# A change to a kernel

A Trainium2 kernel in raw Bass. Each change is traced through the code before it is run; then its result is given, and at the end why.

## The inputs

From the reference program:

~~~python
D_MODEL = 1024
BATCH = 1
SEQ = 256
DEPTH = 2
CHUNK = 64
GDN_HEADS = 8
GDN_DK = 128
GDN_DV = 128
GDN_CONV = 4
GDN_QK = GDN_HEADS * GDN_DK
GDN_V = GDN_HEADS * GDN_DV
GDN_IN = 2 * GDN_QK + 2 * GDN_V + 2 * GDN_HEADS
GDN_DT_MIN = 1e-3
GDN_DT_MAX = 1e-1
S5_GROUP = 16
S5_GROUPS = D_MODEL // S5_GROUP
S5_STATE = 64
S5_DT_MIN = 1e-3
S5_DT_MAX = 1e-1
D_FF = 11 * D_MODEL // 4
N_EXPERTS = 8
TOP_K = 2
D_FF_EXPERT = D_FF // 2
N_EVEN = (DEPTH + 1) // 2
N_ODD = DEPTH // 2
ALPHA = (2 * DEPTH) ** 0.25
BETA_INIT = (8 * DEPTH) ** -0.25
LN_EPS = 1e-5
NORM_EPS = 1e-6
DEPTH_2 = 1
PLE_DIM = 256
CONV_WIDTH = D_MODEL // 2
CONV_HEADS = 8
CONV_K = 3
SGU_WIDTH = D_MODEL // 2
SGU_HEADS = 8
SGU_HEAD_DIM = SGU_WIDTH // SGU_HEADS
CHUNK_2 = 128
MIX_WIDTH = CONV_WIDTH + SGU_WIDTH
IN_PROJ_WIDTH = 3 * CONV_WIDTH + 2 * SGU_WIDTH
N_GROUPS = 4
EXPERTS_PER_GROUP = 8
TOP_K_INNER = 2
D_EXPERT = D_MODEL // 2
EPS = 1e-6
_drawn_inputs = setup_inputs
def setup_inputs(seed=0):
    out = dict(first_inputs(seed))
    for name, value in second_inputs(seed + 1).items():
        if name != "x":
            out[name + "_2"] = value
    return out
def setup_inputs(seed=0):
    import zlib
    import numpy as np
    out = dict(_drawn_inputs(seed))
    spreads = {}
    factors = {'gdn_norm_g': 2.873,
     's5_lam_re': 8.0,
     's5_b_re': 3.083,
     's5_c_re': 3.142,
     'moe_b_router': 8.0,
     'g_sgu_2': 3.185,
     'b_group_2': 6.615,
     'b_router_2': 3.582,
     'g_ple_2': 7.891}
    for name, (base, spread) in spreads.items():
        noise = np.random.default_rng([zlib.crc32(name.encode()), seed]).standard_normal(out[name].shape)
        drawn = base * np.exp(spread * noise) if base else spread * noise
        out[name] = jnp.asarray(drawn.astype(out[name].dtype))
    for name, factor in factors.items():
        out[name] = (out[name] * factor).astype(out[name].dtype)
    return out
~~~

## The kernel

This version passes the check below. Parts that the changes do not touch are left out, as marked.

~~~python
from contextlib import ExitStack
from typing import NamedTuple
import numpy as np
import concourse.bass as bass
from concourse import mybir
F32 = mybir.dt.float32
F32R = mybir.dt.float32r
I32 = mybir.dt.int32
U32 = mybir.dt.uint32
ALU = mybir.AluOpType
ACT = mybir.ActivationFunctionType
AX = mybir.AxisListType
P = 128
SEQ, D = 256, 1024
HALVES, DC = SEQ // P, D // P
HEADS, CHUNK = 8, 64
QKV = 3 * HEADS
# ... lines 18 to 33 left out
LN_EPS, NORM_EPS = 1e-5, 1e-6
UNIT = 4096
# ... lines 36 to 45 left out
        self.sem, self.n = sem, 0
# ... lines 47 to 50 left out
def program(nc, I, out, upto="all"):
    ctx = ExitStack()
    with ctx:
# ... lines 54 to 56 left out
        def sem(name):
            if name not in sems:
                sems[name] = ctx.enter_context(nc.semaphore(name))
            return sems[name]
        xres = sb("xres", [P, HALVES, D])
        consts = sb("consts", [P, 2, P])
        ident, iota = consts[:, 0, :], consts[:, 1, :]
        front = sb("front", [P, UNIT])
        early = front[:, UNIT - 16 * P:].rearrange("p (i c) -> p i c", i=16)
        (cum, negm, blk, first64, last64, before, ones, upto_t, blk32, half_mask, lvl4, lvl5,
# ... lines 67 to 72 left out
        bank = [psum[:, i, :] for i in range(8)]
# ... lines 74 to 96 left out
        conv_w = cs(QKV, TAPS)
# ... lines 98 to 101 left out
        rn = cs(HALVES, 2 * HEADS)
# ... lines 103 to 115 left out
        GX_AT = QKV * (2 * SEQ + TAPS - 1) + 2 * D
        GW_AT = GX_AT + D
        with nc.sbuf_tensor("sb_ring", [P, RING, UNIT], F32) as ring, \
                nc.sbuf_tensor("sb_xT", [P, DC, SEQ], F32) as xT, \
                nc.sbuf_tensor("sb_lnp", [P, 2, D], F32) as lnp, \
                nc.sbuf_tensor("sb_work", [P, WORK], F32) as work:
# ... lines 122 to 125 left out
        with nc.sbuf_tensor("sb_below_gw", [P, GW_AT], F32), \
                nc.sbuf_tensor("sb_gw_r", [P, 3, 2 * D], F32R) as gw_r:
# ... lines 128 to 157 left out
        with nc.sbuf_tensor("sb_spare", [P, UNIT], F32) as spare:
# ... lines 159 to 175 left out
        dve_link = Chain(sem("dve_link"))
        NLOADS = 11
        def phase(n):
            return 4 * (1 + BARRIERS.index(n))
# ... lines 180 to 182 left out
        def mm(o, lhsT, rhs, start=True, stop=True, **kw):
            return nc.tensor.matmul(o, lhsT, rhs, start=start, stop=stop, **kw)
# ... lines 185 to 250 left out
        def row_moments(v, n, h, ins):
# ... lines 252 to 255 left out
            dve_link(v, v.tensor_scalar(rtmp[:, h, :], mv[:, h, 1:2], LN_EPS if n < 4 else NORM_EPS, None, ALU.add))
            v.reciprocal(rtmp[:, h, :], rtmp[:, h, :]).then_inc(sem("var_inv"), 1)
        def rows_at(n):
            return 4 * ROWS_WRITTEN.index(n)
# ... lines 260 to 290 left out
        def turn_half(pe, n, xn, h):
            for q in range(2):
                rows = max(m for m in ROWS_WRITTEN if m <= n)
                pe.wait_ge(sem("rows_normed"), rows_at(rows) + 2 * h + (q + 1 if rows < 4 else 2))
                for c in range(4):
                    ins = pe.transpose(turn_bank(n, h, q)[:, c * P:(c + 1) * P],
                                       xn[:, h, (4 * q + c) * P:(4 * q + c + 1) * P], ident)
# ... lines 298 to 323 left out
        cw(QKV, SEQ + TAPS - 1)
        qkvT = cw(QKV, SEQ)
        zs = cw(HALVES, D)
        IDX = HALVES * HEADS
        DT = cw(IDX, P)
# ... lines 329 to 333 left out
        S = cw(HEADS, P)
        c2 = Carver(work, 0, QKV * (SEQ + TAPS - 1))
# ... lines 336 to 338 left out
        Am = vT.rearrange("p h t -> p (h t)").rearrange("p (i c) -> p i c", i=IDX)
        sq = [t.rearrange("p i c -> p (i c)").rearrange("p (h t) -> p h t", h=HEADS) for t in (Wm, gB)]
        uu, wT, vnew, o_rows = LT, Am, Tm, gB
        oT = kbB.rearrange("p i c -> p (i c)").rearrange("p (h t) -> p h t", h=HEADS)
        HD = HEADS // 2
        def grp(t, G):
            return t[:, HD * G:HD * (G + 1), :]
        def bank3(b):
            return bank[b][:, :].rearrange("p (i c) -> p i c", i=HD)
        def own(t):
            return t.rearrange("p i c -> p (i c)")[:, 0:IDX * CHUNK].rearrange("p (i c) -> p i c", i=IDX)
        DTo, LTo, Uo, Wo, gBo, kbBo, To = (own(t) for t in (DT, LT, Ut, Wm, gB, kbB, Tm))
        A_levels = [t.rearrange("p i c -> p (i c)")[:, IDX * CHUNK:].rearrange("p (i c) -> p i c", i=IDX) for t in (Wm, gB)]
        CH = (slice(0, CHUNK), slice(CHUNK, P))
        def wt_ps(G):
            b = (2, 6)[G % 2]
            return psum[:, b:b + 2, 0:HD * CHUNK].rearrange("p c (i t) -> p c i t", i=HD)
        def bank_own(b, part=0):
            return bank[b][:, HD * CHUNK * part:HD * CHUNK * (part + 1)].rearrange("p (i c) -> p i c", i=HD)
        NGRP = IDX // HD
        gxh, gxl = (s5_in_high[:, 2 * n:2 * n + 2, :].rearrange("p a d -> p (a d)").rearrange("p (k t) -> p k t", k=DC)
                    for n in range(2))
        GD_PIECES = QKV + 8
        def gd_unit(s):
            return U_QKV + s // 4
        def gd_piece(tile, s):
            w = tile[:, gd_unit(s) % RING, (s % 4) * D:(s % 4 + 1) * D]
            return w.rearrange("p (k n) -> p k n", k=DC if s < QKV else 2)
        def gd_buffer(s):
            return gw_r[:, s % 3, 0:D].rearrange("p (k n) -> p k n", k=DC if s < QKV else 2)
        def gd_high(act, s):
            if s < 3:
                act.wait_ge(sem(f"piece_loaded{s}"), 16)
            else:
                unit_ready(act, gd_unit(s))
            r = s - 3
            if 0 <= r < QKV:
                act.wait_ge(sem("qkv_ps"), r + 1)
            elif r >= QKV:
                j, i = divmod(r - QKV, 4)
                if i < 3:
                    act.wait_ge(sem("z_used"), 3 * j + i + 1)
                else:
                    act.wait_ge(sem("z_ps"), 2 * (j + 1))
            act.activation(gd_buffer(s), gd_piece(ring, s), ACT.Copy).then_inc(sem("gdn_high"), 1)
        def gd_low(v, s):
            v.wait_ge(sem("gdn_high"), 1 + s + 1)
            v.tensor_tensor(gd_piece(ring_r, s), gd_piece(ring, s), gd_buffer(s).bitcast(F32), ALU.subtract)\
# ... lines 387 to 393 stand in the diff
                for k in range(DC):
# ... lines 395 to 407 stand in the diff
        def gdn_tensor(pe):
            for c in range(QKV):
                if c >= 4:
                    pe.wait_ge(sem("conv_done"), c - 3)
                gd_split(pe, c)
                wh_, wl_, o = gd_buffer(c), gd_piece(ring_r, c), bank[c % 4][:, 0:SEQ]
                for k in range(DC):
                    mm(o, wh_[:, k, :], gxh[:, k, :], k == 0, False)
                    mm(o, wl_[:, k, :], gxh[:, k, :], False, False)
                    ins = mm(o, wh_[:, k, :], gxl[:, k, :], False, k == DC - 1)
# ... lines 418 to 425 stand in the diff
                wh_, wl_ = gd_buffer(s), gd_piece(ring_r, s)
                for h in range(HALVES):
                    o, t = bank[4 + 2 * j + h][:, :], slice(h * P, (h + 1) * P)
                    for k in range(2):
                        kk = 2 * i + k
                        mm(o, gxh[:, kk, t], wh_[:, k, :], kk == 0, False)
                        mm(o, gxl[:, kk, t], wh_[:, k, :], False, False)
                        ins = mm(o, gxh[:, kk, t], wl_[:, k, :], False, kk == DC - 1)
                    if i == 3:
# ... lines 435 to 441 stand in the diff
            pe.wait_ge(sem("gates_vector"), 3)
            g_all = g_t.rearrange("p h e -> p (h e)")
            mm(bank[3][:, 32:48], cum, g_all)
            mm(bank[3][:, 48:64], blk, g_all)
            for c, t in enumerate((first64, last64)):
                ins = mm(bank[3][:, 64 + 16 * c:80 + 16 * c], t, g_all)
            ins.then_inc(sem("gates_ps"), 1)
            for G in range(NGRP):
                h, h0 = G // 2, HD * (G % 2)
                if G < 2:
                    pe.wait_ge(sem("gates_vector"), (5, 8)[G])
                else:
                    pe.wait_ge(sem("at_done"), G - 1)
                for i in range(HD):
                    for r in CH:
                        mm(bank_own(2 + G % 2)[r, i, :], gBo[:, HD * G + i, :], cum[:, r])
                for i in range(HD):
                    for r in CH:
                        ins = mm(bank_own(2 + G % 2, 1)[r, i, :], kbBo[:, HD * G + i, :], ident[:, r])
                ins.then_inc(sem("decay_ps"), 1)
                if G == 0:
                    pe.wait_ge(sem("z_done"), 2)
                for i in range(HD):
                    for c, r in enumerate(CH):
                        kk = kT[:, h0 + i, h * P + CHUNK * c:h * P + CHUNK * (c + 1)]
                        mm(bank_own(4 + G % 2)[r, i, :], kk, kk)
                for i in range(HD):
                    for c, r in enumerate(CH):
                        t = slice(h * P + CHUNK * c, h * P + CHUNK * (c + 1))
                        ins = mm(bank_own(4 + G % 2, 1)[r, i, :], kT[:, h0 + i, t], qT[:, h0 + i, t])
                ins.then_inc(sem("kq_ps"), 1)
                if G >= 1:
                    pe.wait_ge(sem("rows_done"), G)
                for i in range(HD):
                    ins = pe.transpose(bank[0][:, i * P:(i + 1) * P], kT[:, h0 + i, h * P:(h + 1) * P], ident)
                ins.then_inc(sem("krows_ps"), 1)
                for i in range(HD):
                    ins = pe.transpose(bank[1][:, i * P:(i + 1) * P], vT[:, h0 + i, h * P:(h + 1) * P], ident)
                ins.then_inc(sem("vrows_ps"), 1)
                if G == 0:
                    pe.wait_ge(sem("gates_vector"), 2)
                z_piece(1, G)
            pe.wait_ge(sem("rows_done"), NGRP)
            pe.wait_ge(sem("at_done"), NGRP)
            for m in range(6):
                for G in range(NGRP + 1):
                    if G < NGRP:
                        g = NGRP * m + G
# ... lines 490 to 557 left out
                            ins = mm(bank[4 + b][:, i * P:(i + 1) * P], kd[rows, j, :], vnew[rows, j, :])
                        ins.then_inc(sem("ds_ps"), 1)
                if n % 2 == 1:
                    for b in range(2):
                        if h > 0:
                            pe.wait_ge(sem("o_sum"), b + 1)
                        for i in range(HD):
                            j = HEADS * h + HD * b + i
                            for rr in CH:
                                ins = mm(bank3(6 + b)[rr, i, :], DTo[rr, j, :], vnew[rr, j, :])
                        ins.then_inc(sem("oi_ps"), 1)
            def turned_out(h):
                pe.wait_ge(sem("o_gated"), h + 1)
                for G in (2 * h, 2 * h + 1):
                    for i in range(HD):
                        ins = pe.transpose(bank[G][:, i * P:(i + 1) * P], o_rows[:, HD * G + i, :], ident)
                    ins.then_inc(sem("ot_ps"), 1)
            def projected(h, j):
                unit_ready(pe, U_WOUT + j)
                pe.wait_ge(sem("ot_done"), 2 * h + 2)
                w = slot(U_WOUT + j).rearrange("p (k n) -> p k n", k=DC)
                for k in range(DC):
                    ins = mm(bank[4 + 2 * j + h][:, :], oT[:, k, h * P:(h + 1) * P], w[:, k, :], k == 0, k == DC - 1)
                ins.then_inc(sem("wout_ps"), 1)
            turned_out(0)
            projected(0, 0)
            turned_out(1)
            projected(0, 1)
            projected(1, 0)
            turn_half(pe, 0, xres, 0)
            projected(1, 1)
            awake(10, 4)
        def gdn_scalar(act):
            act.dma_start(conv_w, I["conv_w"]).then_inc(sem("first_loaded"), 16)
            act.wait_ge(sem("first_loaded"), 32)
            act.activation(gxh[:, :, :], xT[:, :, :], ACT.Copy).then_inc(sem("gdn_high"), 1)
            for s in range(3):
                gd_high(act, s)
            for c in range(QKV + 3):
                if c < QKV:
                    act.wait_ge(sem("qkv_ps"), c + 1)
                    act.activation(qkvT[:, c, :], bank[c % 4][:, 0:SEQ], ACT.Copy, scale=conv_w[:, c, TAPS - 1:TAPS])\
                       .then_inc(sem("tap_done"), 1)
                    gd_high(act, c + 3)
                if c >= 3:
                    act.wait_ge(sem("conv_done"), c - 2)
                    act.activation(qkvT[:, c - 3, :], qkvT[:, c - 3, :], ACT.Silu).then_inc(sem("silu_done"), 1)
                if 4 <= c < 2 * HEADS + 4:
# ... lines 606 to 611 stand in the diff
            act.activation(a_log, a_log, ACT.Exp).then_inc(sem("gates_act"), 1)
            gd_high(act, QKV + 3)
            act.activation(sp_a[:, :, :], sp_a[:, :, :], ACT.Ln, bias=1.0).then_inc(sem("gates_act"), 1)
            act.wait_ge(sem("gates_vector"), 2)
            act.activation(rn[:, :, :], rn[:, :, :], ACT.Sqrt).then_inc(sem("gates_act"), 1)
            def z_kept(j, h):
                act.wait_ge(sem("z_ps"), 2 * j + h + 1)
                act.activation(zs[:, h, 512 * j:512 * j + 512], bank[4 + 2 * j + h][:, :], ACT.Copy).then_inc(sem("z_done"), 1)
            gd_high(act, QKV + 4)
            gd_high(act, QKV + 5)
            for h in range(HALVES):
                z_kept(0, h)
            act.wait_ge(sem("gates_vector"), 7)
            act.activation(eg[:, :, :], gc[:, :, :], ACT.Exp).then_inc(sem("gates_act"), 1)
            act.activation(kd_s[:, :, :], kd_s[:, :, :], ACT.Exp).then_inc(sem("gates_act"), 1)
            act.activation(s_scale.rearrange("p (h c) e -> p c h e", c=2),
                           bank[3][:, 64:96].rearrange("p (c h e) -> p c h e", c=2, h=HALVES),
                           ACT.Exp).then_inc(sem("gates_act"), 1)
            gd_high(act, QKV + 6)
            def rows_scaled(G):
                h, h0 = G // 2, HD * (G % 2)
                act.wait_ge(sem("krows_ps"), G + 1)
                for dst, by in ((kd, kd_s), (kbg, kbg_s)):
                    for i in range(HD):
                        act.activation(dst[:, HD * G + i, :], bank[0][:, i * P:(i + 1) * P], ACT.Copy, scale=by[:, h, h0 + i:h0 + i + 1])
                act.wait_ge(sem("vrows_ps"), G + 1)
                for i in range(HD):
                    ins = act.activation(vb[:, HD * G + i, :], bank[1][:, i * P:(i + 1) * P], ACT.Copy, scale=beta[:, h, h0 + i:h0 + i + 1])
                ins.then_inc(sem("rows_done"), 1)
            def decayed(G):
                act.wait_ge(sem("decay_arg"), HD * (G + 1))
                act.activation(grp(DTo, G), grp(DTo, G), ACT.Exp).then_inc(sem("decay_done"), 1)
            act.wait_ge(sem("gates_vector"), 8)
            decayed(0)
            for G in range(NGRP):
                rows_scaled(G)
                if G == 0:
                    gd_high(act, QKV + 7)
                if G + 1 < NGRP:
                    decayed(G + 1)
            for g in range(6 * NGRP):
                act.wait_ge(sem("w_ps"), g + 1)
                if g >= 2 * NGRP:
                    act.wait_ge(sem("wu_ps"), g - 2 * NGRP + 1)
                act.activation(grp(Wo, g % NGRP), bank_own(g % 2), ACT.Copy).then_inc(sem("w_evac"), 1)
                if g in (2, 3):
                    z_kept(1, g - 2)
            for G in range(NGRP):
# ... lines 660 to 662 left out
            for h in range(HALVES):
                act.activation(zs[:, h, :], zs[:, h, :], ACT.Silu).then_inc(sem("z_done"), 1)
            def squared(h):
                for G in (2 * h, 2 * h + 1):
                    act.wait_ge(sem("o_sum"), G + 1)
                    act.activation(grp(Wm, G), grp(o_rows, G), ACT.Square).then_inc(sem("o_squared"), 1)
            def rooted(h):
                act.wait_ge(sem("oms_inv"), h + 1)
                act.activation(of[:, h, :], of[:, h, :], ACT.Sqrt).then_inc(sem("gates_act"), 1)
            squared(0)
            rooted(0)
            squared(1)
            for h in range(HALVES):
                for G in (2 * h, 2 * h + 1):
                    act.wait_ge(sem("ot_ps"), G + 1)
                    act.activation(oT[:, HD * (G % 2):HD * (G % 2) + HD, h * P:(h + 1) * P], bank3(G), ACT.Copy)\
                       .then_inc(sem("ot_done"), 1)
                if h == 0:
                    rooted(1)
            for h in range(HALVES):
                norm_root(act, 0, h)
                turn_half_evacuate(act, 0, None, xT_r, h)
        def gdn_vector(v):
            v.wait_ge(sem("gdn_high"), 1)
            v.tensor_tensor(gxl[:, :, :], xT[:, :, :], gxh[:, :, :].bitcast(F32), ALU.subtract).then_inc(sem("gdn_low"), 1)
            for s in range(3):
                gd_low(v, s)
            def tap(c, k):
                late = TAPS - 1 - k
                acc = qkvT[:, c, late:]
                return v.scalar_tensor_tensor(acc, bank[c % 4][:, 0:SEQ - late], conv_w[:, c, k:k + 1], acc, ALU.mult, ALU.add)
            for c in range(QKV + 2):
                if c < QKV:
                    v.wait_ge(sem("tap_done"), c + 1)
                    tap(c, 2).then_inc(sem("tap2_done"), 1)
                if 1 <= c <= QKV:
                    v.wait_ge(sem("tap2_done"), c)
                    tap(c - 1, 1).then_inc(sem("tap1_done"), 1)
                if c >= 2:
                    v.wait_ge(sem("tap1_done"), c - 1)
                    tap(c - 2, 0).then_inc(sem("conv_done"), 1)
                if c < QKV:
                    gd_low(v, c + 3)
            v.wait_ge(sem("gates_ps"), 1)
            v.wait_ge(sem("small_loaded"), 16 * NLOADS)
            dve_link(v, v.tensor_copy(ba[:, :, :], bank[6][:, 0:32].rearrange("p (h n) -> p h n", h=HALVES)))
            dve_link(v, v.tensor_tensor(sp_t[:, :, :], ba[:, :, HEADS:], bc(dt_bias, 1, HALVES), ALU.add))
            dve_link(v, v.tensor_scalar(sp_a[:, :, :], sp_t[:, :, :], -1.0, None, ALU.mult))
# ... lines 711 to 719 stand in the diff
            dve_link(v, v.reciprocal(beta[:, :, :], beta[:, :, :]))
            gd_low(v, QKV + 3)
            v.wait_ge(sem("gates_act"), 3)
            dve_link(v, v.tensor_tensor(sp_t[:, :, :], sp_t[:, :, :], sp_a[:, :, :], ALU.add))
            v.scalar_tensor_tensor(g_t[:, :, :], sp_t[:, :, :], -1.0, bc(a_log, 1, HALVES), ALU.mult, ALU.mult)\
             .then_inc(sem("gates_vector"), 1)
            v.wait_ge(sem("gates_vector"), 3)
            v.tensor_copy(gBo[:, :, :], bc(g_t.rearrange("p a b -> p (a b)"), 2, CHUNK)).then_inc(sem("gates_vector"), 1)
            v.wait_ge(sem("gates_act"), 4)
            dve_link(v, v.tensor_tensor(kb_s[:, :, :], rn[:, :, HEADS:], beta[:, :, :], ALU.mult))
# ... lines 730 to 736 stand in the diff
                            ALU.subtract).then_inc(sem("gates_vector"), 1)
            v.wait_ge(sem("gates_act"), 7)
            v.tensor_tensor(kbg_s[:, :, :], kb_s[:, :, :], eg[:, :, :], ALU.mult)
            v.tensor_tensor(kd_s[:, :, :], kd_s[:, :, :], rn[:, :, HEADS:], ALU.mult).then_inc(sem("gates_vector"), 1)
            def masked(m, G):
                if m >= 2:
                    v.wait_ge(sem("w_ps"), NGRP * (m - 2) + G + 1)
                    v.wait_ge(sem("u_done"), G + 1)
                v.wait_ge(sem("lt_done"), G + 1)
                v.tensor_tensor(grp(A_levels[m % 2], G), grp(LTo, G), bc(lvl[m], 1, HD), ALU.mult).then_inc(sem("a_done"), 1)
            for G in range(NGRP):
                h, h0 = G // 2, HD * (G % 2)
                v.wait_ge(sem("decay_ps"), G + 1)
                for i in range(HD):
                    v.scalar_tensor_tensor(DTo[:, HD * G + i, :], bank_own(2 + G % 2)[:, i, :], gc[:, h, h0 + i:h0 + i + 1],
                                           neg_own, ALU.subtract, ALU.add).then_inc(sem("decay_arg"), 1)
                if G > 0:
                    gd_low(v, QKV + 4 + G)
                v.wait_ge(sem("kq_ps"), G + 1)
                v.wait_ge(sem("decay_done"), G + 1)
                for i in range(HD):
                    ins = v.scalar_tensor_tensor(LTo[:, HD * G + i, :], bank_own(4 + G % 2)[:, i, :],
                                                 rn[:, h, HEADS + h0 + i:HEADS + h0 + i + 1], DTo[:, HD * G + i, :],
                                                 ALU.mult, ALU.mult)
                dve_link(v, ins)
                v.tensor_tensor(grp(LTo, G), grp(LTo, G), bank_own(2 + G % 2, 1), ALU.mult).then_inc(sem("lt_done"), 1)
                for i in range(HD):
                    ins = v.scalar_tensor_tensor(DTo[:, HD * G + i, :], bank_own(4 + G % 2, 1)[:, i, :],
                                                 rn[:, h, HEADS + h0 + i:HEADS + h0 + i + 1], DTo[:, HD * G + i, :],
                                                 ALU.mult, ALU.mult)
                ins.then_inc(sem("at_done"), 1)
                masked(0, G)
            v.wait_ge(sem("at_done"), NGRP)
            for G in range(NGRP):
                masked(1, G)
            for m in range(6):
                for G in range(NGRP):
                    g = NGRP * m + G
                    idb = bc(ident_own, 1, HD)
                    if m == 0:
                        v.wait_ge(sem("w_evac"), g + 1)
                        v.tensor_tensor(grp(To, G), idb, grp(Wo, G), ALU.subtract).then_inc(sem("t_done"), 1)
                        v.wait_ge(sem("a_done"), g + 1)
                        v.tensor_tensor(grp(Uo, G), idb, grp(A_levels[0], G), ALU.subtract).then_inc(sem("u_done"), 1)
                        masked(2, G)
                        continue
                    v.wait_ge(sem("wu_ps"), g - NGRP + 1)
                    if m < 5:
                        v.wait_ge(sem("t_done"), g - NGRP + 1)
                        v.tensor_tensor(grp(To, G), grp(To, G), bank_own(2 + g % 2), ALU.subtract).then_inc(sem("t_done"), 1)
                    v.wait_ge(sem("u_done"), g - NGRP + 1)
                    v.tensor_tensor(grp(Uo, G), grp(Uo, G), bank_own(4 + g % 2), ALU.subtract).then_inc(sem("u_done"), 1)
                    if m < 4:
                        masked(m + 2, G)
            for G in range(NGRP):
                v.wait_ge(sem("uu_ps"), G + 1)
                v.tensor_copy(grp(uu, G), bank3(G % 2)).then_inc(sem("uu_done"), 1)
            v.wait_ge(sem("uu_done"), NGRP)
            v.wait_ge(sem("t_done"), 5 * NGRP)
            def inverted(h):
                v.wait_ge(sem("o_squared"), 2 * h + 2)
                m, o, r = oms[:, h, :], of[:, h, :], rq_s[:, h, :]
                dve_link(v, v.tensor_reduce(m, Wm[:, HEADS * h:HEADS * (h + 1), :], AX.X, ALU.add))
                dve_link(v, v.tensor_tensor(m, m, r, ALU.mult))
                dve_link(v, v.tensor_tensor(m, m, r, ALU.mult))
                dve_link(v, v.tensor_scalar(m, m, 1.0 / P, NORM_EPS, ALU.mult, ALU.add))
                v.reciprocal(o, m).then_inc(sem("oms_inv"), 1)
# ... lines 804 to 810 stand in the diff
                ins.then_inc(sem("o_gated"), 1)
            for n in range(2 * HALVES):
                h, r = n // 2, CHUNK * (n % 2)
                rows = slice(r, r + CHUNK)
                for b in range(2):
                    j = slice(HEADS * h + HD * b, HEADS * h + HD * b + HD)
                    if n == 0:
                        v.tensor_copy(vnew[rows, j, :], uu[rows, j, :]).then_inc(sem("vnew_done"), 1)
                    else:
                        v.wait_ge(sem("ws_ps"), 2 * (n - 1) + b + 1)
                        v.tensor_tensor(vnew[rows, j, :], uu[rows, j, :], bank3(b)[rows], ALU.subtract).then_inc(sem("vnew_done"), 1)
                for b in range(2):
                    j = slice(HEADS * h + HD * b, HEADS * h + HD * b + HD)
                    if n == 0:
                        v.memset(o_rows[rows, j, :], 0.0).then_inc(sem("o1_done"), 1)
                    else:
                        v.wait_ge(sem("qs_ps"), 2 * (n - 1) + b + 1)
                        v.tensor_tensor(o_rows[rows, j, :], bank3(2 + b)[rows], bc(eg[rows, h, HD * b:HD * b + HD], 2, P),
                                        ALU.mult).then_inc(sem("o1_done"), 1)
                if n < 2 * HALVES - 1:
                    for e in range(HEADS):
                        if e % HD == 0:
                            v.wait_ge(sem("ds_ps"), 2 * n + e // HD + 1)
                        src = bank[4 + e // HD][:, (e % HD) * P:(e % HD + 1) * P]
                        if n == 0:
                            ins = v.tensor_copy(S[:, e, :], src)
                        else:
                            v.wait_ge(sem("state_done"), HEADS * (n - 1) + e + 1)
                            ins = v.scalar_tensor_tensor(S[:, e, :], S[:, e, :], s_scale[:, n, e:e + 1], src, ALU.mult, ALU.add)
                        ins.then_inc(sem("state_done"), 1)
                if n == 3:
                    gated(0)
                if n % 2 == 1:
                    v.wait_ge(sem("o1_done"), 2 * (n + 1))
                    for b in range(2):
                        j = slice(HEADS * h + HD * b, HEADS * h + HD * b + HD)
                        v.wait_ge(sem("oi_ps"), 2 * h + b + 1)
                        v.tensor_tensor(o_rows[:, j, :], o_rows[:, j, :], bank3(6 + b), ALU.add).then_inc(sem("o_sum"), 1)
                if n == 2:
                    inverted(0)
                if n == 3:
                    inverted(1)
            gated(1)
            def x_low(h):
                for q in range(2):
                    o = (slice(None), slice(4 * q, 4 * q + 4), slice(h * P, (h + 1) * P))
                    v.wait_ge(sem("xT_ready"), 2 * h + q + 1)
                    v.tensor_tensor(xl[o], bank3(2 * h + q), xT_r[o].bitcast(F32), ALU.subtract).then_inc(sem("xl_ready"), 1)
            for h in range(HALVES):
                for j in range(2):
                    if h == 1 and j == 1:
                        x_low(0)
                    v.wait_ge(sem("wout_ps"), 2 * h + j + 1)
                    xs = xres[:, h, 512 * j:512 * j + 512]
                    ins = v.scalar_tensor_tensor(xs, xs, ALPHA, bank[4 + 2 * j + h][:, :], ALU.mult, ALU.add)
                    norm_stats(v, 0, xres, h, j, ins)
# ... lines 867 to 872 stand in the diff
                z_h = zs[:, h, :].rearrange("p (e d) -> p e d", e=HEADS)
                g.tensor_tensor(z_h, z_h, bc(norm_g, 1, HEADS), ALU.mult).then_inc(sem("zg_done"), 1)
        def load_norm(eng, n):
            eng.dma_start(lnp[:, 0, :], I["ln_rows"][n, 0]).then_inc(sem("lnp_loaded"), 16)
            eng.dma_start(lnp[:, 1, :], I["ln_rows"][n, 1]).then_inc(sem("lnp_loaded"), 16)
        fw = Carver(work, 0, WORK)
        bt = fw(DC, 2 * STEP, P)
        y_at = fw.at
        y_re, y_im = ([None] * STEP for _ in range(2))
        for j in range(STEP):
            y_re[j], y_im[j] = fw(PAIRS, 32), fw(PAIRS, 32)
        s5_phase_at = fw.at
        cosT = fw(PAIRS, NSTEP)
        sinT = fw(PAIRS, NSTEP)
        assert fw.at == FFN_R_AT
        uT = fw(DC, SEQ)
        s5_hid = fw(DC, SEQ)
        rot_r, rot_i, pw_r, pw_i, decay4, pw_sq = (fw(PAIRS) for _ in range(6))
        s5_tmp_at = fw.at
        NP2 = DC * S5_STATE + PAIRS
        fp = Carver(work, s5_tmp_at, WORK)
        rho, sn, ar, ai = (fp(NP2) for _ in range(4))
        assert fp.at == K0_AT
        bbar_r, bbar_i = (work[:, WORK - (2 - i) * D:WORK - (1 - i) * D].rearrange("p (a b) -> p a b", a=PAIRS) for i in range(2))
        assert K0_AT + D <= WORK - 2 * D
        fp = Carver(work, 0, y_at)
        lam_re, lam_im, dt, lr, th, kk_, t0 = (fp(NP2) for _ in range(7))
        t1 = spare[:, 3 * D:3 * D + NP2]
        cc_ = Carver(work, s5_phase_at, s5_phase_at + 2 * PAIRS * NSTEP)
        b1_re, b1_im, m1 = cc_(PAIRS, 32), cc_(PAIRS, 32), cc_(PAIRS, 32)
        cc_ = Carver(work, y_at + 4 * D, y_at + 2 * STEP * D)
        b2_re, b2_im, br_, bi_, m2, abr, abi = (cc_(DC, S5_STATE) for _ in range(7))
        fr = Carver(ffn_r, 0, 3 * D + 2 * SEQ)
        xl = fr(DC, SEQ)
        ff_hh, ff_hl = fr(3, SEQ), fr(3, SEQ)
        ff_high = [lnp_r[:, 0, :], lnp_r[:, 1, :], k0_r[:, :]]
        ff_silu = [s5_hid[:, 6 + i, :] for i in range(2)]
        FF_ORDER = []
        for b, nch in enumerate(FF_BLOCKS * 2):
            for c in range(nch):
                FF_ORDER += [("g", b, c), ("u", b, c)] + ([("d", b, c - 2)] if c >= 2 else [])
            FF_ORDER += [("d", b, nch - 2), ("d", b, nch - 1)]
        FF_PIECES = len(FF_ORDER)
        NCH = 2 * sum(FF_BLOCKS)
        TWO_PI = 2 * np.pi
        C1 = float(np.float32(6.28125))
        C2 = float(np.float32(TWO_PI - C1))
        C2 = float(np.frombuffer((np.frombuffer(np.float32(C2).tobytes(), np.uint32) & 0xFFFFF000).tobytes(), np.float32)[0])
# ... lines 921 to 924 left out
        def ff_unit(s):
            kind, b, c = FF_ORDER[s]
            return U_FFN + 3 * b + "gud".index(kind)
# ... lines 928 to 980 left out
        def ffn_scalar(act):
            for s in range(FF_PIECES + 5):
# ... lines 983 to 994 left out
                if 0 <= s - 4 < FF_PIECES and FF_ORDER[s - 4][0] == "g":
# ... lines 996 to 998 left out
                    if f >= 3:
                        act.wait_ge(sem("ffn_used"), FF_ORDER.index(("d",) + ff_bc(f - 3)) + 1)
# ... lines 1001 to 1207 left out
        d_diag = spare[:, 3 * D:4 * D].rearrange("p (z c) -> p z c", z=DC)
# ... lines 1209 to 1218 left out
        def own_step(n):
            for q in range(DC):
                for part, (b, y) in enumerate(((bbar_r, y_re[n]), (bbar_i, y_im[n]))):
                    for i in range(PQ):
                        ins = mm(own_ps(n)[32 * i:32 * i + 32, q, :], b[:, PQ * q + i, :], y[:, PQ * q + i, :],
                                 part == 0, part == 1, skip_group_check=True)
            if n == STEP - 2:
                ins.then_inc(sem("k0_ps"), 1)
        def s5_tensor(pe):
# ... lines 1228 to 1242 left out
            def read_out(z):
# ... lines 1244 to 1250 left out
                mm(yb[:, :, STEP - 1], d_diag[:, z, :], u[:, :, STEP - 1], True, False, skip_group_check=True)
                for n in range(STEP - 1):
                    mm(yb[:, :, n:STEP - 1], k_own[n][:, z, :], u[:, :, 0:STEP - 1 - n], False, False, skip_group_check=True)
                pe.wait_ge(sem("s5_post"), z + 1)
                for part, y in enumerate((y_re, y_im)):
                    hh = rotb[z % 2][:, 4 + part, :, :]
                    for i in range(PQ):
                        mm(yb[32 * i:32 * i + 32, :, STEP - 1], y[0][:, PQ * z + i, :], hh[:, i, :], False, part == 1,
                           skip_group_check=True)
                    for n in range(STEP - 1):
                        for i in range(PQ):
                            ins = mm(yb[32 * i:32 * i + 32, 1:, n], y[n + 1][:, PQ * z + i, :], hh[:, i, 0:NSTEP - 1], False, part == 1,
                                     skip_group_check=True)
# ... lines 1264 to 1274 left out
            for m in range(2):
                for k in range(DC):
                    mm(bank[0][:, EXPERTS * m:EXPERTS * (m + 1)], ones, w_ln[:, m, k, :], k == 0, k == DC - 1)
            for z in range(DC - 3, DC):
                read_out(z)
            def turned(h, q):
                pe.wait_ge(sem("glu_summed"), 2 * q + h + 1)
                for c in range(4):
                    ins = pe.transpose(bank[2 * q + h][:, c * P:(c + 1) * P],
                                       xres[:, h, 512 * q + c * P:512 * q + (c + 1) * P], ident)
# ... lines 1285 to 1383 left out
        def s5_gpsimd(g):
# ... lines 1385 to 1390 left out
            for z in range(DC):
                g.tensor_scalar(d_diag[:, z, :], ident, s5_d[:, z:z + 1], None, ALU.mult).then_inc(sem("d_made"), 1)
# ... lines 1393 to 1527 left out
        def rank_tensor(pe, n, mask, ne):
            pe.wait_ge(sem("mask_ready"), 2 * n + 1)
            mm(bank[0][:, 0:ne], before, mask[:, 0, :])
            mm(bank[0][:, ne:2 * ne], ones, mask[:, 0, :], True, False)
            mm(bank[0][:, ne:2 * ne], before, mask[:, 1, :], False, True)
            mm(bank[1][:, 0:ne], ones, mask[:, 0, :], True, False)
            mm(bank[1][:, 0:ne], ones, mask[:, 1, :], False, True).then_inc(sem("rank_ps"), 1)
# ... lines 1535 to 1634 left out
        def moe1_tensor(pe):
# ... lines 1636 to 1660 left out
            def up(e, name, o):
                n = FF_BLOCKS[int(name[1])] * P
                slots = slice(P * (e % 2), P * (e % 2) + P)
                for ab in range(2):
                    i = 2 * M1_STREAM.index(name) + ab
# ... lines 1666 to 1671 left out
            def turn(e, b, o):
                pe.wait_ge(dved, M1_DVE[e, f"h{b}"])
                for c in range(FF_BLOCKS[b]):
                    ins = pe.transpose(o[:, c * P:(c + 1) * P], e_hid[:, c * P:(c + 1) * P], ident)
                ins.then_inc(step, 1)
            def down(e, b, ab):
                i = 2 * M1_STREAM.index(f"d{b}") + ab
# ... lines 1679 to 1686 left out
            def down_last():
                i = 2 * M1_STREAM.index("d2")
# ... lines 1689 to 1700 left out
            for e in range(EXPERTS):
# ... lines 1702 to 1724 left out
                if even:
                    for o in range(2):
                        for h in range(HALVES):
                            ins = pe.transpose(bank[6][:, SEQ * o + P * h:SEQ * o + P * (h + 1)],
                                               sel_pair[:, h, P * o:P * (o + 1)].bitcast(F32), ident)
# ... lines 1730 to 1967 left out
        def home2(n):
# ... lines 1969 to 1971 left out
            if i == 3:
                return spare[:, :]
# ... lines 1974 to 2013 left out
        def moe2_tensor(pe):
# ... lines 2015 to 2057 left out
            def turn(g):
                pe.wait_ge(dved, M2_DVE[g, "h"])
                for c in range(4):
                    ins = pe.transpose(bank[2][:, c * P:(c + 1) * P], e_hid[:, c * P:(c + 1) * P], ident)
# ... lines 2062 to 2069 left out
            for g in range(PACKS):
# ... lines 2071 to 2086 left out
                if even:
                    for o in range(2):
                        for h in range(HALVES):
                            ins = pe.transpose(bank[3][:, SEQ * o + P * h:SEQ * o + P * (h + 1)],
                                               sel_pair[:, h, P * o:P * (o + 1)].bitcast(F32), ident)
# ... lines 2092 to 2303 left out
        def overflow_body_tensor(pe, n):
            nb, x = len(OVER_BLOCKS[n]), OVER_X[n]
            step = sem(f"over_step{n}")
            with pe.Fori(0, OVER_EXPERTS[n]) as it:
# ... lines 2308 to 2313 left out
                for h in range(HALVES):
                    ins = pe.transpose(bank[3][:, P * h:P * (h + 1)], selg[:, h, :], ident)
                ins.then_inc(step, 1)
                for b, nch in enumerate(OVER_BLOCKS[n]):
# ... lines 2318 to 2326 left out
                    for c in range(nch):
                        ins = pe.transpose(bank[2][:, c * P:(c + 1) * P], e_hid[:, c * P:(c + 1) * P], ident)
# ... lines 2329 to 2431 left out
        def mix2_tensor(pe):
            pe.wait_ge(sem("x_split"), 4)
            for j in range(3):
# ... lines 2435 to 2437 left out
                if j == 0:
                    pe.wait_ge(sem("mix2_operand"), HALVES)
                    for h in range(HALVES):
                        ins = mm(bank[6][:, h * P:(h + 1) * P], ones, r_diag[:, h, :])
# ... lines 2442 to 2458 left out
            def gates_turned():
                pe.wait_ge(sem("gelu2_done"), 2 * HALVES)
                for h in range(HALVES):
                    pe.wait_ge(sem("ysgu_done"), h + 1)
                    for c in range(NC2):
                        ins = pe.transpose(bank[h][:, c * P:(c + 1) * P], vg[:, h, c * P:(c + 1) * P], ident)
# ... lines 2465 to 2488 left out
            def turned(h, q):
                pe.wait_ge(sem("rows_normed"), rows_at(5) + 2 * q + h + 1)
                for c in range(4):
                    ins = pe.transpose(bank[4 + 2 * q + h][:, c * P:(c + 1) * P],
                                       xres[:, h, 512 * q + c * P:512 * q + (c + 1) * P], ident)
# ... lines 2494 to 2550 left out
        def mix2_vector(v):
# ... lines 2552 to 2554 left out
            for h in range(HALVES):
                v.wait_ge(sem("rstd_ready"), 2 * 4 + h + 1)
                v.tensor_scalar(r_diag[:, h, :], ident, rstd[:, h, :], None, ALU.mult).then_inc(sem("mix2_operand"), 1)
# ... lines 2558 to 2591 left out
            for h in range(HALVES):
# ... lines 2593 to 2595 left out
                dve_link(v, v.tensor_scalar(vrs[:, h, :], vmv[:, h, 1:2], NORM_EPS, None, ALU.add))
# ... lines 2597 to 2652 left out
        def sums_tensor(pe):
            for i in QUARTERS:
                pe.wait_ge(sem("m2_dve"), M2_DVE[PACKS, f"c{i}"])
                for c in range(4):
                    ins = pe.transpose(combine_bank(i)[:, c * P:(c + 1) * P],
                                       xres[:, i // 2, 512 * (i % 2) + c * P:512 * (i % 2) + (c + 1) * P], ident)
# ... lines 2659 to 2754 left out
        def _(sp):
# ... lines 2756 to 2828 left out
            if LAST >= 4:
                WIDE, NARROW = ("g0", "u0", "g1", "u1", "d0", "d1"), ("g2", "u2", "d2")
                def expert_load(e, j):
# ... lines 2832 to 2834 left out
                    if s in WIDE:
                        load(u, I["moe1_wide"][e, WIDE.index(s)])
                    else:
                        load(u, I["moe1_last"][e, NARROW.index(s)], 3 * D)
# ... lines 2839 to 3000 left out
    I = {name: nc.dram_tensor(name, a.shape, F32, kind="ExternalInput").ap() for name, a in arrays.items()}
# ... lines 3002 to 3023 left out
def layouts(inp):
# ... lines 3025 to 3038 left out
    A["conv_w"] = inp["gdn_conv_w"][0].reshape(TAPS, QKV, P).transpose(2, 1, 0)
# ... lines 3040 to 3107 left out
~~~

## The check

Each version is built for the chip and then run in the instruction-level simulator with its race detector on. The run must end, and the outputs must be finite and agree with the reference within bounds. A version can fail by a data race, a semaphore race, a deadlock, NaN or inf, wrong values, a read of memory that it has not written, or a refusal by the build. The simulator fills memory that was never written with NaN and refuses most reads of bytes that still belong to an earlier tile. The race detector takes semaphore waits and drains, with what follows from them, as order. Queue order serves between TensorE's matmuls and transposes, except in the row-tile case below; on another engine it does not order a compute instruction's write after an earlier compute instruction's read, whatever the distance. It also counts as data races, when nothing orders them, two engines on one PSUM bank and 32-partition quadrant, reads included; two matmuls from different row tiles of one tiling mode into one bank and quadrant; and two Pool instructions in which different Q7 cores both read or both write the same 16 partitions, the cores being counted from each operand's start partition. A wait on an engine's compute instruction covers its earlier compute instructions. Most reads of SBUF or PSUM bytes last written under another tensor's name are refused, padding included.

## Change 1, to the kernel above

~~~diff
--- before.py
+++ after.py
@@ -387,7 +387,10 @@
              .then_inc(sem("gdn_low"), 1)
         def gd_split(pe, s):
             pe.wait_ge(sem("gdn_low"), 1 + s + 1)
-        GATES_AT, SUMS_BEHIND = 8, 8
+        GATES_AT = 8
+        SUMS_AT = (10, 14, 18, 22)
+        sums_kept, pick_one = (DT.rearrange("p i c -> p (i c)")[:, a:b] for a, b in ((0, SEQ), (SEQ, SEQ + 63)))
+        sums_rows = bank[7][:, SEQ:2 * SEQ].rearrange("p (h i s) -> p h i s", h=HALVES, i=4)[:, :, :, 0:4].rearrange("p h i j -> p h j i")
         def gate_logits(pe):
             pe.wait_ge(sem("small_loaded"), 16 * NLOADS)
             for h in range(HALVES):
@@ -395,13 +398,21 @@
                     ins = mm(bank[6][:, 16 * h:16 * h + 16], xT[:, k, h * P:(h + 1) * P], w_ba[:, k, :],
                              k == 0, k == DC - 1)
             ins.then_inc(sem("gates_ps"), 1)
-        def head_sums(pe, e):
-            pe.wait_ge(sem("sq_done"), e + 1)
-            for h in range(HALVES):
-                ins = mm(bank[7][:, 2 * HEADS * h + e:2 * HEADS * h + e + 1],
-                         sq[e // HEADS][:, e % HEADS, h * P:(h + 1) * P], ones[:, 0:1])
-            if e == 2 * HEADS - 1:
+        def head_sums(pe, r):
+            pe.wait_ge(sem("sq_done"), 4 * r + 4)
+            if r == 0:
+                pe.wait_ge(sem("zg_done"), 3)
+            for i in range(4):
+                e = 4 * r + i
+                ins = mm(bank[7][32 * i:32 * i + 32, 0:SEQ], pick_one[:, 31 - r:63 - r], sq[e // HEADS][:, e % HEADS, :],
+                         r == 0, r == 3, skip_group_check=True)
+            if r == 3:
                 ins.then_inc(sem("gates_ps"), 1)
+        def sums_turn(pe):
+            pe.wait_ge(sem("sq_done"), 2 * HEADS + 1)
+            for h in range(HALVES):
+                ins = pe.transpose(bank[7][:, SEQ + h * P:SEQ + (h + 1) * P], sums_kept[:, h * P:(h + 1) * P], ident)
+            ins.then_inc(sem("gates_ps"), 1)
         def awake(n, b):
             for _ in range(n):
                 mm(bank[b][:, 0:P], ident, ident)
@@ -418,8 +429,8 @@
                 ins.then_inc(sem("qkv_ps"), 1)
                 if c == GATES_AT:
                     gate_logits(pe)
-                if SUMS_BEHIND <= c < SUMS_BEHIND + 2 * HEADS:
-                    head_sums(pe, c - SUMS_BEHIND)
+                if c in SUMS_AT:
+                    head_sums(pe, SUMS_AT.index(c))
             def z_piece(j, i):
                 s = QKV + 4 * j + i
                 gd_split(pe, s)
@@ -435,7 +446,9 @@
                         ins.then_inc(sem("z_ps"), 1)
                 if i < 3:
                     ins.then_inc(sem("z_used"), 1)
-            for i in range(4):
+            z_piece(0, 0)
+            sums_turn(pe)
+            for i in range(1, 4):
                 z_piece(0, i)
             pe.wait_ge(sem("conv_done"), QKV)
             pe.wait_ge(sem("silu_done"), QKV)
@@ -606,6 +619,9 @@
                     act.wait_ge(sem("silu_done"), c - 3)
                     act.activation(sq[(c - 4) // HEADS][:, (c - 4) % HEADS, :], qkvT[:, c - 4, :], ACT.Square)\
                        .then_inc(sem("sq_done"), 1)
+                if c == QKV:
+                    act.wait_ge(sem("gates_ps"), 2)
+                    act.activation(sums_kept, bank[7][:, 0:SEQ], ACT.Copy).then_inc(sem("sq_done"), 1)
             act.wait_ge(sem("gates_vector"), 1)
             act.activation(beta[:, :, :], ba[:, :, 0:HEADS], ACT.Exp, scale=-1.0).then_inc(sem("gates_act"), 1)
             act_link(act, act.activation(sp_a[:, :, :], sp_a[:, :, :], ACT.Exp, scale=-1.0))
@@ -711,9 +727,8 @@
             v.tensor_tensor(sp_a[:, :, :], sp_a[:, :, :], sp_t[:, :, :], ALU.max).then_inc(sem("gates_vector"), 1)
             v.wait_ge(sem("gates_vector"), 1)
             dve_link(v, v.tensor_scalar(sp_t[:, :, :], sp_t[:, :, :], 0.0, None, ALU.max))
-            v.wait_ge(sem("gates_ps"), 2)
-            dve_link(v, v.tensor_scalar(rn[:, :, :], bank[7][:, 0:4 * HEADS].rearrange("p (h n) -> p h n", h=HALVES),
-                                        NORM_EPS, None, ALU.add))
+            v.wait_ge(sem("gates_ps"), 3)
+            dve_link(v, v.tensor_scalar(rn.rearrange("p h (j i) -> p h j i", i=4), sums_rows, NORM_EPS, None, ALU.add))
             v.reciprocal(rn[:, :, :], rn[:, :, :]).then_inc(sem("gates_vector"), 1)
             v.wait_ge(sem("gates_act"), 1)
             dve_link(v, v.tensor_scalar(beta[:, :, :], beta[:, :, :], 1.0, None, ALU.add))
@@ -730,7 +745,7 @@
             v.tensor_copy(kbBo[:, :, :], bc(kb_s.rearrange("p a b -> p (a b)"), 2, CHUNK)).then_inc(sem("gates_vector"), 1)
             v.tensor_scalar(rq_s[:, :, :], rn[:, :, 0:HEADS], float(P) ** -0.5, None, ALU.mult)
             gd_low(v, QKV + 4)
-            v.wait_ge(sem("gates_ps"), 3)
+            v.wait_ge(sem("gates_ps"), 4)
             v.tensor_copy(gc[:, :, :], bank[3][:, 32:48].rearrange("p (h n) -> p h n", h=HALVES)).then_inc(sem("gates_vector"), 1)
             v.wait_ge(sem("gates_vector"), 6)
             v.tensor_tensor(kd_s[:, :, :], bank[3][:, 48:64].rearrange("p (h n) -> p h n", h=HALVES), gc[:, :, :],
@@ -804,7 +819,7 @@
             def gated(h):
                 v.wait_ge(sem("gates_act"), 8 + h)
                 dve_link(v, v.tensor_tensor(of[:, h, :], of[:, h, :], rq_s[:, h, :], ALU.mult))
-                v.wait_ge(sem("zg_done"), h + 1)
+                v.wait_ge(sem("zg_done"), 3 + h + 1)
                 for e in range(HEADS):
                     o_h = o_rows[:, HEADS * h + e, :]
                     ins = v.scalar_tensor_tensor(o_h, o_h, of[:, h, e:e + 1], zs[:, h, P * e:P * (e + 1)], ALU.mult, ALU.mult)
@@ -867,6 +882,9 @@
                 norm_half(v, 0, xres, xres, h)
             x_low(1)
         def gdn_gpsimd(g):
+            g.memset(pick_one[:, 0:31], 0.0).then_inc(sem("zg_done"), 1)
+            g.memset(pick_one[:, 31:32], 1.0).then_inc(sem("zg_done"), 1)
+            g.memset(pick_one[:, 32:63], 0.0).then_inc(sem("zg_done"), 1)
             g.wait_ge(sem("small_loaded"), 16 * NLOADS)
             for h in range(HALVES):
                 g.wait_ge(sem("z_done"), 4 + h + 1)
~~~

### Trace

1. The diff, hunk by hunk.
 - Constants: `SUMS_AT = (10, 14, 18, 22)`. `sums_kept` is DT columns 0:256 and `pick_one` is DT columns 256:319. `sums_rows` is a permuted view of bank 7, columns 256:512.
 - `head_sums(pe, r)`: four matmuls of 32 output partitions into bank 7, columns 0:256; waits on `sq_done` and `zg_done`. `sums_turn`: two transposes into bank 7, columns 256:512, adding one `gates_ps`.
 - The PE loop calls the sums at four values of c, and `sums_turn` goes between `z_piece(0, 0)` and `z_piece(0, 1)`.
 - ACT at c == 24: copies bank 7 to `sums_kept`, adding one `sq_done`.
 - DVE: the `gates_ps` waits go from 2 to 3 and from 3 to 4, and `rn` comes from `sums_rows`.
 - `gated`: `zg_done` threshold raised by 3. Pool: three memsets of `pick_one`, each adding one `zg_done`.

2. Indices of the sums. `pick_one` has its 1.0 at column 31. For r=0 the slice is 31:63, so the one stands at index 0. For r=2 it is 29:61, index 2. For r=3 it is 28:60, index 3. Each slice is 32 wide and inside the 63 columns that the memsets cover (31+1+31). With `e = 4r + i`, output row 32i+r receives the partition sum of head e at 256 tokens, and the other rows receive zero. Heads 0, 9 and 15 land on rows 0, 32+2=34 and 96+3=99.

3. Indices of the turn. Transpose h puts row 32i+s of token h*128+p at column 256 + 128h + 32i + s of partition p. `sums_rows` splits 256 as h=2, i=4, s=32, keeps s=0..3 and reorders to h, j, i. `rn` is [128, 2, 16], split as e = 4j+i. Both views are [128, 2, 4, 4], and element (h, j, i) is head 4j+i on both sides. The values are those the old code stored at 16h+e.

4. Do the accumulation flags survive four groups in one bank? r=0 starts in each quadrant i. By the Trainium skill's PSUM page, `first_mm` clears the bank only in the quadrants written, so i=1 does not clear i=0's bits. r=1, 2 add and r=3 adds last. Between rounds PE writes banks 0..3, and bank 6 held the logits at c=8, so nothing clears bank 7's bits. The transposes to columns 256:512 come after r=3, so a clear there harms no open group. K is 128 in all of them, so the tiles differ only by column and no row-tile conflict exists. All 128 partitions of columns 0:256 are written before ACT copies them.

5. Waits of `head_sums`. ACT squares head c-4 at its trip c, so `sq_done` is 4, 8, 12, 16 after trips 7, 11, 15, 19. PE asks for these at c=10, 14, 18, 22, having already issued qkv for 11, 15, 19, 23 pieces. ACT's trip 19 needs `qkv_ps` 20 and `conv_done` 17, and both need only earlier PE trips. No cycle.

6. ACT trip 24 waits `gates_ps` 2. `gate_logits` gives 1 and r=3 at c=22 gives 2. Its `conv_done` 22 comes from DVE trip 23 before that trip's `gd_low(v, 26)`. The copy then makes `sq_done` 17, which is what `sums_turn` asks (2*8+1). PE reaches it after `z_piece(0, 0)`, whose low half is s=24, made at DVE trip 21. ACT's `gd_high(act, 27)` waits `z_used` 1, given by that same z piece. `z_piece(0, 1)` and `(0, 2)` use s=25, 26 from trips 22, 23. `z_piece(0, 3)` needs `gd_low` 27, which follows `rn`, which waits `gates_ps` 3 from `sums_turn`, already issued. This closes too.

7. Counts. `gates_ps` is now 1 logits, 2 sums, 3 turn, 4 cumulative matmuls. DVE waits 1, 3, 4 and ACT waits 2. All increments are PE's, in program order. `zg_done` reaches 3 from memsets, then 4 and 5; PE waits 3 and `gated` waits 4, 5. The increments come from Pool alone. Printed lines show no other waiter on these; left-out lines cannot be checked.

8. Bank 7 between engines. PE writes columns 0:256, ACT reads after `gates_ps` 2, and PE's next bank 7 write waits `sq_done` 17. DVE reads after `gates_ps` 3, which follows ACT's read. The next PE write is `z_piece(1, 0)` to bank 7, behind `gates_vector` 2, the reciprocal after DVE's read of it. No two engines meet there.

9. Does DT hold something live? Line 116's `GX_AT` equals 24*259 + 24*256 + 2048, which is the carver position after `zs`, so DT starts there. `gw_r` starts at `GX_AT + D`, so it overlays DT from column 1024. Columns 0:319 lie below it, and no `gd_buffer` write touches them. `gxh` and `gxl` sit in `s5_in_high`, whose placement is left out. Writer and reader both name DT's own tensor.

10. Reuse of those bytes. `DTo` is DT columns 0:1024, so DVE's first `DTo[:, 0, :]` overwrites `sums_kept`. It waits `decay_ps` 1, a PE increment after all head sums and transposes; a wait on PE's instruction covers its earlier ones. PE itself waited for ACT's copy (`sq_done` 17) and Pool's memsets (`zg_done` 3), so both writes are ordered as well.

11. `sq[1]` is gB, overwritten by `gBo`. DVE does that after waiting `gates_ps` 3, which covers the reads of r=2 and r=3. The removed wait at 2 loses nothing. `Wo` over `sq[0]` waits `w_ps`, later still.

12. Legality. The Pool memsets are SBUF fp32, each starting at partition 0 with disjoint columns, so cores keep their own partitions. ACT and DVE may read PSUM; DVE takes one PSUM tensor. PE output starts are 0, 32, 64, 96. Each output is at most 256 fp32, inside one bank. Multiplying by 1.0 and adding zeros keeps the sums at fp32 matmul accuracy, as the old ones-vector product did.

13. Weighing. The riskiest new access is `sums_kept`/`pick_one` in DT. `decay_ps` closes its later reuse, and the `GX_AT` arithmetic separates it from `gw_r`. The residual risk is an unseen user of that gap or an unseen waiter on a shifted count. The forecast is that the version passes.

Verdict before the run: it passes the check (chance of passing: 87 in 100).

### Result

The version passed the check.

## Why change 1 passed

A near version failed with a data race:

~~~text
RaceCondition: Single-core race (core 0)
WRITE(sb_s5_in_high) without proper synchronization with prior op WRITE(sb_spare) which is Pool instruction #5, but this WRITE is only synchronized with Pool instructions through #4.
Prior Instruction I-15581 :  PL Memset out=[dt.float32@sb_spare_set+256:[[4096, 128], [1, 31]]] mode=Const constant=0  update:S[zg_done]++1
Current Instruction I-10430 : ACT Activation wait:S[first_loaded]>=32 out=[dt.float32r@sb_s5_in_high_set:[[4096, 128], [1, 2048]]] in=[dt.float32@sb_xT_set:[[2048, 128], [1, 2048]], 0, 1, 0] func=ActivationFunctionType.Copy  update:S[gdn_high]++1
~~~

From that version to this one:

~~~diff
--- before.py
+++ after.py
@@ -390,5 +390,5 @@
         GATES_AT = 8
         SUMS_AT = (10, 14, 18, 22)
-        sums_kept, pick_one = spare[:, 0:SEQ], spare[:, SEQ:SEQ + 63]
+        sums_kept, pick_one = (DT.rearrange("p i c -> p (i c)")[:, a:b] for a, b in ((0, SEQ), (SEQ, SEQ + 63)))
         sums_rows = bank[7][:, SEQ:2 * SEQ].rearrange("p (h i s) -> p h i s", h=HALVES, i=4)[:, :, :, 0:4].rearrange("p h i j -> p h j i")
         def gate_logits(pe):
~~~

The place most likely to break is the memory under `pick_one`. Pool's three memsets stand at the head of `gdn_gpsimd` with no wait in front, so their bytes must be free of other users until PE has read them. The line that keeps this right is `sums_kept, pick_one = (DT.rearrange(...)[:, a:b] ...)`: columns 0:319 of `DT`. `GX_AT` is 24*515 + 2048, the carved offset of `DT` if its carver starts at 0, and `gw_r` starts `D` columns later. The first later writer printed is DVE's `DTo`, behind `v.wait_ge(sem("decay_ps"), G + 1)`, a PE increment after the sums and the turn. PE's `zg_done` 3 and `sq_done` 17 waits order the memsets and the ACT copy as well.

The near version differs only in that line and used `spare[:, SEQ:SEQ + 63]`. Its message pairs the memset at `sb_spare_set+256`, 31 columns, with ACT's 2048-column copy into `sb_s5_in_high_set`, the write of `gxh`. The two tensors must therefore share addresses. ACT waits only `first_loaded` >= 32, which says nothing about that Pool memset. The deciding rule comes from the message: writes by two engines to the same bytes need a synchronised order.

On a chip. No chip run of this version is shown, and a pass in the simulator leaves that open.

The trace in hindsight. Step 9 decided the case with step 10: the first places `pick_one` in `DT` below `gw_r`, the second orders the reuse through `decay_ps`. Step 9 rested partly on left-out lines, since the start of the carver and the placement of `s5_in_high` are not printed; the near run shows that this placement was the real danger. Step 11 is incomplete: it names `Wo` over `sq[0]`, but `A_levels[0]`, the upper half of `Wm`, is written earlier by `masked(0, G)`, and DVE's earlier `gates_ps` 3 wait covers it. The pass settles, for the simulator, the doubts of step 13 about an unseen user of the gap and an unseen waiter on a shifted count.

To carry over. When a change puts scratch data in an existing buffer and its first writer has no wait, check which other tensor names share those addresses and whether their writes are ordered with it, besides the later reuse under the same name.
